# A change to a kernel

A Trainium2 kernel in Tile. Each change is traced through the code before it is run; then its result is given, and at the end why.

## The inputs

From the reference program:

~~~python
D_MODEL = 1024
BATCH = 1
SEQ = 512
DEPTH = 1
CHUNK = 64
Q_BLOCK = 128
MLA_HEADS = 8
MLA_NOPE = 64
MLA_ROPE = 32
MLA_QK = MLA_NOPE + MLA_ROPE
MLA_V = 64
Q_LORA = 256
KV_LORA = 128
ROPE_BASE = 10000.0
CA_HEADS = 8
CA_HEAD_DIM = 64
LEFT_CHUNKS = 8
BAND = (LEFT_CHUNKS + 1) * CHUNK
MAX_REL = 256
MLA_WIDTH = MLA_HEADS * MLA_V
CA_WIDTH = CA_HEADS * CA_HEAD_DIM
IN_WIDTHS = (Q_LORA, KV_LORA, MLA_ROPE, CA_WIDTH, CA_WIDTH, CA_WIDTH, D_MODEL, D_MODEL)
IN_WIDTH = Q_LORA + KV_LORA + MLA_ROPE + 3 * CA_WIDTH + 2 * D_MODEL
N_GROUPS = 4
EXPERTS_PER_GROUP = 8
N_EXPERTS = N_GROUPS * EXPERTS_PER_GROUP
TOP_K = 2
EXPERT_FF = 256
NORM_EPS = 1e-6
NEG_INF = -1e30
N_MOD = 6
DEPTH_2 = 2
N_HEADS = 8
HEAD_DIM = D_MODEL // N_HEADS
IDX_HEADS = 8
IDX_DIM = 64
IDX_TOPK_MAX = 256
N_KV_GROUPS = 2
HEADS_PER_GROUP = N_HEADS // N_KV_GROUPS
CMP_LEN = 32
CMP_STRIDE = 16
CMP_HID = 256
SLC_BLK = 64
N_SLC_MAX = 16
WIN = 512
D_FF = 4 * D_MODEL
REL_BUCKETS = 32
Q_BLK = 128
def setup_inputs(seed=0):
    out = dict(first_inputs(seed))
    for name, value in second_inputs(seed + 1).items():
        if name != "x":
            out[name + "_2"] = value
    return out
def setup_inputs(seed=0):
    import zlib
    import numpy as np
    out = dict(_drawn_inputs(seed))
    spreads = {}
    factors = {'g_mix': 2.709,
     'g_q': 6.94,
     'g_kv': 2.857,
     'b_re': 3.14,
     'g_attn_2': 3.684,
     'g_mlp_2': 5.001,
     'a_g_q_lat_2': 4.937,
     'a_g_kv_lat_2': 8.0,
     'a_g_k_idx_2': 5.03,
     'g_kv_shared_2': 41.803,
     'cmp_pos_k_2': 5.766,
     'g_final_2': 31.525,
     'cmp_pos_v_2': 8.0}
    for name, (base, spread) in spreads.items():
        noise = np.random.default_rng([zlib.crc32(name.encode()), seed]).standard_normal(out[name].shape)
        drawn = base * np.exp(spread * noise) if base else spread * noise
        out[name] = __import__('jax').numpy.asarray(drawn.astype(out[name].dtype))
    for name, factor in factors.items():
        out[name] = (out[name] * factor).astype(out[name].dtype)
    return out
~~~

## The kernel

This version passes the check below. Parts that the changes do not touch are left out, as marked.

~~~python
import math
import numpy as np
import concourse.bass as bass
import concourse.tile as tile
from concourse import mybir
F32 = mybir.dt.float32
F32R = mybir.dt.float32r
I32 = mybir.dt.int32
AF = mybir.ActivationFunctionType
OP = mybir.AluOpType
AX = mybir.AxisListType
T = 512
D = 1024
KD = 8
# ... lines 15 to 18 left out
class Ctx:
    pass
class Kern:
    def __init__(self, tc, A, out, dbg=None, stop=None):
        self.tc = tc
        self.nc = tc.nc
        self.A = A
# ... lines 26 to 33 left out
    def dump(self, name, tile_ap):
        if name in self.dbg:
            self.nc.sync.dma_start(self.dbg[name], tile_ap)
# ... lines 37 to 39 left out
    def mm(self, ps, l, r, start, stop):
        self.nc.tensor.matmul(ps, lhsT=l, rhs=r, start=start, stop=stop)
# ... lines 42 to 45 left out
    def split(self, src, hi, lo, scale=None, pool=False):
        nc = self.nc
        if scale is None:
            nc.scalar.copy(hi, src)
        else:
            nc.scalar.activation(out=hi, in_=src, func=AF.Copy, scale=scale)
        if pool:
            return nc.gpsimd.tensor_tensor(out=lo, in0=src, in1=fv(hi), op=OP.subtract)
        if scale is None:
            return nc.vector.tensor_tensor(out=lo, in0=src, in1=fv(hi), op=OP.subtract)
        return nc.vector.scalar_tensor_tensor(out=lo, in0=src, scalar=scale, in1=fv(hi), op0=OP.mult, op1=OP.subtract)
    def wload(self, name, c, pool=False):
# ... lines 58 to 60 left out
        shape = list(raw.shape)
        hi = self.wp.tile(shape, F32R, tag="wh", name="wh", bufs=2)
        lo = self.wp.tile(shape, F32R, tag="wl", name="wl", bufs=2)
        self.split(raw, hi, lo, pool=pool)
        return hi, lo
    def preload(self, name, c, pool=False):
        self.ahead[name, c] = self.wload(name, c, pool)
    def wraw(self, name, c):
        src = self.A[name][c]
        raw = self.wp.tile(list(src.shape), F32, tag="wr", name="wr", bufs=self.nwr)
        self.nc.sync.dma_start(raw, src)
        return raw
    def bank(self, tag, shape=(128, T)):
        pool = {"mm": self.pmm, "s": self.pss, "t": self.pst, "o": self.pso}[tag]
        return pool.tile(list(shape), F32, tag=tag, name=tag)
    def proj_gen(self, name, blocks, xh, xl, evac, banks=("mm",), hooks=(), half=False):
        pend = []
        hold = max([n for n, _ in hooks], default=-1)
        blocks = list(blocks)
        for n, b in enumerate(blocks):
            hi, lo = self.wload(name, b)
            if n + 1 < len(blocks):
                self.preload(name, blocks[n + 1])
            kk, m = hi.shape[1], hi.shape[2]
            ps = self.bank(banks[n % len(banks)])
            for k in range(kk):
                self.mm3(ps[:m], hi[:, k], lo[:, k], xh[k], xl[k], k == 0, k == kk - 1)
                if half and 2 * (k + 1) == kk:
                    yield
            pend.append((b, ps))
            for at, f in hooks:
                if at == n:
                    f()
            if n >= hold:
                for x in pend:
                    evac(*x)
                pend = []
            yield
# ... lines 99 to 111 stand in the diff
        nc.vector.tensor_tensor(out=t2, in0=t2, in1=v, op=OP.mult)
        nc.vector.tensor_scalar(t2, t2, -0.5, 1.5, op0=OP.mult, op1=OP.add)
        nc.vector.tensor_tensor(out=y, in0=y, in1=t2, op=OP.mult)
    def sums(self, sqs, rows=128):
        ps = self.bank("o", (128, 4 * len(sqs)))
        for j, sq in enumerate(sqs):
# ... lines 118 to 126 stand in the diff
        return nat, self.bcast_rows(nat)
    def bcast_rows(self, nat):
        nc = self.nc
        dg = self.rbp.tile([128, 4, 128], F32, tag="dg", name="dg", bufs=1)
        nc.vector.tensor_tensor(out=dg, in0=self.ident.unsqueeze(1).broadcast_to((128, 4, 128)),
                                in1=nat.unsqueeze(2).broadcast_to((128, 4, 128)), op=OP.mult)
        pb = self.bank("o")
        self.mm(pb, self.ones, dg.rearrange("p a b -> p (a b)"), True, True)
        rb = self.rbp.tile([128, T], F32, tag="rb", name="rb", bufs=3)
        nc.scalar.copy(rb, pb)
        return rb
    def square(self, acc, src, rows=128, scale=1.0, pool=False):
        nc = self.nc
        first = acc is None
        s = self.rbp.tile([128, T], F32, tag="sq", name="sq", bufs=4)
        nc.scalar.activation(out=s[:rows], in_=src, func=AF.Square, scale=scale)
        if first:
            return s
        (nc.gpsimd if pool else nc.vector).tensor_tensor(out=acc[:rows], in0=acc[:rows], in1=s[:rows], op=OP.add)
        return acc
    def sumsq(self, blocks, rows=128):
        acc = None
        for b in blocks:
            acc = self.square(acc, b, rows)
        return acc
    def norm(self, gain=None, both=None):
        st = Ctx()
        st.gain, st.both, st.acc, st.acc2, st.xh, st.xl = gain, both, None, None, [], []
        self.nx = st
        return st
    def norm_block(self, k):
        st, x = self.nx, self.xT[:, k]
        if st.gain is not None:
            st.xh.append(self.X("xh", F32R))
            st.xl.append(self.X("xl", F32R))
            self.split(x, st.xh[k], st.xl[k], st.gain[:, k:k + 1])
# ... lines 163 to 171 stand in the diff
        n = 128 * (i + 1)
        s = self.pss.tile([128, T], F32, tag="s", name="s")
        q = slice(128 * i, 128 * i + 128)
        self.mm(s[:, :n], qh[:, q], kh[:, :n], True, False)
        self.mm(s[:, :n], qh[:, q], kl[:, :n], False, False)
        self.mm(s[:, :n], ql[:, q], kh[:, :n], False, extra is None)
# ... lines 178 to 180 left out
    def softmax(self, i, s, master, gate=None):
# ... lines 182 to 184 left out
        p = self.ph.tile([128, T], F32, tag="p", name="p", bufs=self.np)
        mx = self.small.tile([128, 4], F32, tag="mx", name="mx", bufs=8)
        nc.vector.tensor_tensor_reduce(out=p[:, :n], in0=s[:, :n], in1=master[:, c0:c0 + n], scale=1.0, scalar=-3.0e38,
                                       op0=OP.add, op1=OP.max, accum_out=mx[:, 0:1])
        nc.vector.tensor_scalar(mx[:, 1:2], mx[:, 0:1], -1.0, None, op0=OP.mult)
        nc.scalar.activation(out=p[:, :n], in_=p[:, :n], func=AF.Exp, bias=mx[:, 1:2], accum_out=mx[:, 2:3])
# ... lines 191 to 193 left out
    def transp(self, i, p):
        nc = self.nc
        n = 128 * (i + 1)
        ps = self.pst.tile([128, T], F32, tag="t", name="t")
        for j in range(i + 1):
            b = slice(128 * j, 128 * j + 128)
            nc.tensor.transpose(ps[:, b], p[:, b], self.ident)
        pt = self.ph.tile([128, T], F32, tag="pt", name="pt", bufs=3)
        self.copy(pt[:, :n], ps[:, :n])
        return pt
# ... lines 204 to 209 left out
    def attend_pair(self, qs, ks, masters, vs, dst):
        o = self.pso.tile([128, T], F32, tag="o", name="o")
        for i in range(4):
            pts = []
            for e in range(2):
                s = self.scores(i, *qs[e], *ks[e])
                pts.append(self.transp(i, self.softmax(i, s, masters[e])))
# ... lines 217 to 221 left out
    def pipe(self, steps, lag):
        x, y = [], []
        for n in range(len(steps) + lag + 1):
            if n < len(steps):
                x.append(steps[n][0]())
            if lag <= n < len(steps) + lag:
                y.append(steps[n - lag][1](x[n - lag]))
            if n > lag:
                steps[n - lag - 1][2](y[n - lag - 1])
    def run(self):
        tc, nc, A = self.tc, self.nc, self.A
# ... lines 233 to 261 left out
    def pools(self, ctx):
        tc = self.tc
        pool = lambda name, bufs, **kw: ctx.enter_context(tc.tile_pool(name=name, bufs=bufs, **kw))
        PS = dict(space=bass.MemoryType.PSUM)
        self.const = pool("const", 1)
        self.small = pool("small", 4)
        self.rbp = pool("rbp", 2)
        self.ar = pool("ar", 1)
# ... lines 270 to 273 left out
    def phase(self, name):
        return self.tc.tile_pool(name=name, bufs=1)
    def X(self, name, dt=F32):
        return self.ar.tile([128, T], dt, tag="x", name=name, bufs=40)
    def XS(self, name, n, dt=F32):
        return [self.X(f"{name}{i}", dt) for i in range(n)]
    def O(self, name, dt=F32):
        return self.ar.tile([128, T], dt, tag="o", name=name, bufs=8)
    def R(self, name):
        return self.ar.tile([128, KD, T], F32, tag="r", name=name, bufs=1)
    def P(self, tag, bufs, dt=F32):
        return self.ph.tile([128, T], dt, tag=tag, name=tag, bufs=bufs)
    def setup(self):
        nc, A, c = self.nc, self.A, self.const
# ... lines 288 to 291 left out
        self.ones = c.tile([128, 128], F32, name="ones")
# ... lines 293 to 300 left out
    def trig(self):
        nc, A = self.nc, self.A
        R = slice(64, 128)
# ... lines 304 to 323 left out
        ps = self.bank("o", (128, 128))
        for _ in range(n):
            self.mm(ps, self.ones, self.ones, True, True)
    def ada_gen(self, groups):
        nc, cact = self.nc, self.cact
        for g in groups:
            acc = self.ph.tile([128, T], F32, tag="ada", name="ada", bufs=1)
# ... lines 331 to 346 left out
    def start(self):
        nc, A = self.nc, self.A
# ... lines 349 to 361 left out
        with self.phase("start") as self.ph:
# ... lines 363 to 385 left out
            nat = self.nat_rstd(ps, D)
# ... lines 387 to 408 left out
    def pair_steps(self, prep, evac, at=1, lag=1):
# ... lines 410 to 434 left out
    def block1_mixer(self):
        nc, A = self.nc, self.A
# ... lines 437 to 442 left out
        with self.phase("mla") as self.ph:
# ... lines 444 to 458 left out
            R = slice(64, 128)
# ... lines 460 to 467 left out
            def values(c):
                hi, lo = self.wload("w_vb", c)
# ... lines 470 to 476 left out
            nat = self.small.tile([128, 8], F32, tag="nat8", name="nat8")
# ... lines 478 to 489 left out
            scale = 96.0 ** -0.5
# ... lines 491 to 505 left out
            kbuf = [(self.X("kh", F32R), self.X("kl", F32R)) for _ in range(3)]
            kbuf.append((self.P("kh", 1, F32R), self.P("kl", 1, F32R)))
# ... lines 508 to 511 left out
            def prep(hp):
                if hp % 2 == 0:
                    self.split(self.wraw("w_uq", hp // 2), wq, wql)
                pk = self.bank("mm")
                w = slice(128 * hp, 128 * hp + 128)
                self.mm3(pk, wk[:, w], wkl[:, w], lath[2], latl[2], True, True)
                qs, ks, vs = [], [], []
                for e in range(2):
                    h = 2 * hp + e
                    kh, kl = kbuf[h % 4]
                    self.split(pk[64 * e:64 * e + 64], kh[0:64], kl[0:64])
                    pq = self.bank("mm")
                    w = slice(128 * (h % 4), 128 * (h % 4) + 128)
# ... lines 525 to 527 left out
                    self.mul(qf, pq, mq)
                    nc.vector.tensor_tensor(out=qf[64:96], in0=qf[64:96], in1=qf[96:128], op=OP.add)
                    qh, ql = self.O("qh", F32R), self.O("ql", F32R)
                    self.split(qf[0:96], qh[0:96], ql[0:96], pool=True)
                    qs.append((qh[0:96], ql[0:96]))
                    ks.append((kh[0:96], kl[0:96]))
                    vs.append([v[:, 64 * h:64 * h + 64] for v in va])
                return qs, ks, [mask0, mask0], vs
            def ev_in(b, ps):
                if b < 6:
                    ev_qk(b + 2, ps)
                else:
                    g = self.X("gate")
                    nc.scalar.activation(out=g, in_=ps, func=AF.Tanh, scale=0.5)
                    gate.append(g)
            proj = self.proj_gen("w_in", range(14), hh, hl, ev_in, half=True)
# ... lines 544 to 546 left out
            for _ in ada:
                pass
        ob = [self.O(f"ob{i}") for i in range(4)]
        oh, ol = [None] * 8, [None] * 8
        def split_o(i, o):
            oh[i], ol[i] = self.X("oh", F32R), self.X("ol", F32R)
            self.split(o, oh[i], ol[i])
        self.np = 6
        with self.phase("band") as self.ph:
            def prep(hp):
                qh, ql, kh, kl = [self.X("qkb", F32R) for _ in range(4)]
                self.split(qkb[:, hp], qh, ql)
                self.split(qkb[:, 4 + hp], kh, kl)
                qs, ks, vs, ms = [], [], [], []
                for e in range(2):
                    h = 2 * hp + e
                    m = self.P("ms", 4)
                    nc.sync.dma_start(m, A["rel_bias"][h])
                    nc.gpsimd.memset(m[0:64, 448:512], NEG)
                    r = slice(64 * e, 64 * e + 64)
                    qs.append((qh[r], ql[r]))
                    ks.append((kh[r], kl[r]))
                    ms.append(m)
                    vs.append([v[:, 64 * h:64 * h + 64] for v in vb])
# ... lines 571 to 574 left out
            for g in self.fillers:
                for _ in g:
                    pass
# ... lines 578 to 581 left out
        with self.phase("mixout") as self.ph:
            self.preload("w_in", 14)
            for i, o in enumerate(oa + ob):
                split_o(i, o)
            xT = self.xT = self.R("xT")
            nc.sync.dma_start(xT, A["x"].rearrange("k p t -> p k t"))
            mh, ml = [], []
            gb = []
            def ev_gate(b, ps):
                g = self.P("gb", 2)
                nc.scalar.activation(out=g, in_=ps, func=AF.Tanh, scale=0.5)
                gb.append(g)
            for m in range(8):
                self.preload("w_oab", m)
                self.proj_tr("w_in", [14 + m], hh, hl, ev_gate)
                hi, lo = self.wload("w_oab", m)
                self.preload(*(("w_in", 15 + m) if m < 7 else ("w_out", 0)))
                part = []
                for e in range(2):
                    ps = self.bank("s")
                    for k in range(4):
                        self.mm3(ps, hi[:, 4 * e + k], lo[:, 4 * e + k], oh[4 * e + k], ol[4 * e + k], k == 0, k == 3)
                    t = self.P("mt", 4)
                    nc.vector.scalar_tensor_tensor(out=t, in0=(gate[m], gb[m])[e], scalar=1.0, in1=ps, op0=OP.add, op1=OP.mult)
                    part.append(t)
                nc.vector.tensor_tensor(out=part[0], in0=part[0], in1=part[1], op=OP.add)
                mh.append(self.O("mh", F32R))
                ml.append(self.P("ml", 8, F32R))
# ... lines 610 to 619 stand in the diff
        n = shape[-1]
        v = self.ph.tile(shape, F32, tag="fo", name="fo", bufs=2)
        nc.vector.scalar_tensor_tensor(out=v, in0=is_, scalar=-64.0, in1=iota, op0=OP.mult, op1=OP.add)
        m = self.ph.tile(shape[:2], F32, tag="fm", name="fm", bufs=2)
        nc.vector.tensor_reduce(out=m, in_=v, axis=AX.X, op=OP.min)
        oh = self.ph.tile(shape, F32, tag=name, name=name, bufs=1)
        nc.vector.tensor_tensor(out=oh, in0=v, in1=m.unsqueeze(2).broadcast_to(shape), op=OP.is_equal)
        return oh
    def moe_prelude(self):
# ... lines 629 to 633 left out
        wr, ws = [self.X(n)[:, 0:288].rearrange("p (k e) -> p k e", e=36) for n in ("wrout", "wshift")]
        nc.sync.dma_start(wr, self.A["w_route"])
        br = self.vec("b_route")
        self.mul(ws, wr, mod[:, 24:32].unsqueeze(2).broadcast_to((128, KD, 36)))
        self.mul(wr, wr, a2.unsqueeze(2).broadcast_to((128, KD, 36)))
        pb = self.bank("o", (128, 36))
        for k in range(KD):
            self.mm(pb, self.ones, ws[:, k], k == 0, k == KD - 1)
        nc.vector.tensor_tensor(out=br, in0=br, in1=pb, op=OP.add)
        self.wr, self.br = wr, br
        self.dgA, self.shrow = self.XS("dgA", 2), self.XS("shrow", 2)
        for half in range(2):
            d = self.X("dgS")
            pt = self.bank("t")
            for k in range(4):
                b = slice(128 * k, 128 * k + 128)
                j = 4 * half + k
                nc.gpsimd.tensor_scalar(self.dgA[half][:, b], self.ident, a2[:, j:j + 1], 1.0, op0=OP.mult, op1=OP.mult)
# ... lines 652 to 680 stand in the diff
            return ph.tile([128, 4], F32, name=name)
        def bc(ap, n):
            return ap.unsqueeze(2).broadcast_to((128, 4, n))
        def soft(src, n, name):
            m = t4(name + "m")
            nc.vector.tensor_reduce(out=m, in_=src, axis=AX.X, op=OP.max)
            e = tl(name + "e", n)
            nc.vector.tensor_tensor(out=e, in0=src, in1=bc(m, n), op=OP.subtract)
            nc.scalar.activation(out=e, in_=e, func=AF.Exp)
# ... lines 690 to 694 left out
        def best(e, n, name):
            mx = t4(name + "x")
            nc.vector.tensor_reduce(out=mx, in_=e, axis=AX.X, op=OP.max)
            is_ = tl(name + "i", n)
            nc.vector.tensor_tensor(out=is_, in0=e, in1=bc(mx, n), op=OP.is_equal)
            return self.first_onehot(is_, io[:, 0:n].unsqueeze(1).broadcast_to((128, 4, n)), [128, 4, n], name), mx
        ge = soft(lg[:, :, 0:4], 4, "g")
        yield
        goh, gmx = best(ge, 4, "go")
        prod = ph.tile([128, 4, 4, 8], F32, name="prod")
        el = lg[:, :, 4:36].rearrange("p t (g e) -> p t g e", g=4)
        es = tl("es", 8)
        for t in range(4):
            nc.vector.tensor_tensor(out=prod[:, t], in0=el[:, t], in1=goh[:, t].unsqueeze(2).broadcast_to((128, 4, 8)), op=OP.mult)
            nc.vector.tensor_reduce(out=es[:, t], in_=prod[:, t].rearrange("p g e -> p e g"), axis=AX.X, op=OP.add)
        ee = soft(es, 8, "e")
        yield
        o1, m1 = best(ee, 8, "o1")
        ee2 = tl("ee2", 8)
        nc.vector.scalar_tensor_tensor(out=ee2, in0=o1, scalar=-4.0, in1=ee, op0=OP.mult, op1=OP.add)
        o2, m2 = best(ee2, 8, "o2")
        R = []
        for j, oh in enumerate((o1, o2)):
            r = ph.tile([128, 4, 4, 8], F32, name=f"R{j}")
            for t in range(4):
# ... lines 720 to 734 stand in the diff
        nc.vector.tensor_tensor(out=gw, in0=gw, in1=gmx, op=OP.mult)
        den = t4("den")
        nc.vector.tensor_tensor(out=den, in0=m1, in1=m2, op=OP.add)
        nc.vector.reciprocal(den, den)
        nc.vector.tensor_tensor(out=den, in0=den, in1=gw, op=OP.mult)
        wts = ph.tile([128, 4, 2], F32, name="wts")
        nc.vector.tensor_tensor(out=wts[:, :, 0], in0=m1, in1=den, op=OP.mult)
        nc.vector.tensor_tensor(out=wts[:, :, 1], in0=m2, in1=den, op=OP.mult)
        cw = tl("cw", 32)
        tmp = tl("tmp32", 32)
# ... lines 745 to 750 stand in the diff
        cnt = ph.tile([128, 32], F32, name="cnt")
        nc.vector.tensor_copy(cnt, ps[:, 4])
        nb = ph.tile([128, 32], F32, name="nb")
        nc.vector.tensor_scalar(nb, cnt, 64.0, None, op0=OP.is_gt)
        for j in range(2, 8):
            nc.vector.scalar_tensor_tensor(out=nb, in0=cnt, scalar=64.0 * j, in1=nb, op0=OP.is_gt, op1=OP.add)
        inc = [ph.tile([128, 32], F32, name=f"inc{j}") for j in range(2)]
        cur = nb
        for j, s in enumerate((1, 2, 4, 8, 16)):
            nx = inc[j % 2]
            nc.vector.tensor_copy(nx[:, 0:s], cur[:, 0:s])
            nc.vector.tensor_tensor(out=nx[:, s:], in0=cur[:, s:], in1=cur[:, :32 - s], op=OP.add)
            cur = nx
        eb = ph.tile([1, 16, 32], F32, name="eb")
        nc.vector.tensor_tensor(out=eb, in0=cur[0:1].unsqueeze(1).broadcast_to((1, 16, 32)),
                                in1=io[0:1, 0:16].unsqueeze(2).broadcast_to((1, 16, 32)), op=OP.is_le)
# ... lines 767 to 770 left out
        nc.vector.tensor_scalar(npair, io[0:1, 0:8], 2.0, 2.0, op0=OP.mult, op1=OP.add)
        nc.vector.tensor_tensor(out=npair, in0=npair, in1=cur[0:1, 31:32].broadcast_to((1, 8)), op=OP.is_lt)
        nc.vector.tensor_reduce(out=ebs[:, 16:17], in_=npair, axis=AX.X, op=OP.add)
        ids = ph.tile([1, 17], I32, name="ids")
        nc.vector.tensor_copy(ids, ebs)
        yield
        so = ph.tile([128, 32], F32, name="so")
        nc.vector.tensor_tensor(out=so, in0=cur, in1=nb, op=OP.subtract)
        nc.vector.tensor_scalar(so, so, 64.0, -64.0, op0=OP.mult, op1=OP.add)
        slot = tl("slot", 32)
        nc.vector.tensor_tensor(out=slot, in0=pos, in1=so.unsqueeze(1).broadcast_to((128, 4, 32)), op=OP.add)
        ov = tl("ov", 32)
        nc.vector.tensor_scalar(ov, pos, 64.0, None, op0=OP.is_ge)
        nc.vector.scalar_tensor_tensor(out=slot, in0=slot, scalar=1.0, in1=ov, op0=OP.add, op1=OP.mult)
        oslot = ph.tile([128, 4, 2], F32, name="oslot")
        for j in range(2):
# ... lines 787 to 795 stand in the diff
        gu, dn = [], []
        for c in range(4):
            w = self.ph.tile([128, 2, 512], F32, tag="wm", name="wm", bufs=12)
            nc.sync.dma_start(w, self.A["w_gu"][s, c].rearrange("a p k n -> p (a k) n"))
            gu += [w[:, 0], w[:, 1]]
        for f in range(2):
            w = self.ph.tile([128, 2, 512], F32, tag="wm", name="wm", bufs=12)
            nc.sync.dma_start(w.rearrange("p h n -> p (h n)"), self.A["w_dn"][s, f].rearrange("a p n -> p (a n)"))
            dn.append(w)
        return gu, lambda f, half: dn[f][:, half]
    def load_expert_parts(self, e):
        nc = self.nc
        s = bass.ds(e, 1)
        gu, dn = [], []
        for k in range(KD):
            gu.append(self.X("wx"))
            nc.sync.dma_start(gu[k], self.A["w_gu"][s, k // 2][:, :, k % 2].rearrange("a p n -> p (a n)"))
        for f in range(2):
            for half in range(2):
                dn.append(self.X("wx"))
                nc.sync.dma_start(dn[-1], self.A["w_dn"][s, f][:, :, 512 * half:512 * half + 512].rearrange("a p n -> p (a n)"))
        return gu, lambda f, half: dn[2 * f + half]
    def up(self, st, q, load):
        nc, ph = self.nc, self.ph
        ws = [load(e) for e in st.es[q]]
        ps = self.bank("s")
        c0 = 128 * q
        for k in range(KD):
            for e in range(2):
                self.mm(ps[64 * e:64 * e + 64], st.xg[k][:, c0 + 64 * e:c0 + 64 * e + 64], ws[e][0][k], k == 0, k == KD - 1)
        hid = ph.tile([128, 256], F32, tag="hid", name="hid", bufs=2)
        nc.scalar.activation(out=hid, in_=ps[:, 0:256], func=AF.Silu)
        nc.vector.tensor_tensor(out=hid, in0=hid, in1=ps[:, 256:512], op=OP.mult)
        return ws, hid
    def down(self, st, q, ws, hid):
        nc, ph = self.nc, self.ph
        pt = self.bank("o", (128, 2, 128))
        for f in range(2):
            nc.tensor.transpose(pt[:, f], hid[:, 128 * f:128 * f + 128], self.ident)
        ht = ph.tile([128, 2, 128], F32, tag="ht", name="ht", bufs=2)
        nc.scalar.copy(ht, pt)
        yh, yl = [], []
        for half in range(2):
            py = self.bank("t")
            for f in range(2):
                for e in range(2):
                    self.mm(py[64 * e:64 * e + 64], ht[:, f, 64 * e:64 * e + 64], ws[e][1](f, half), f == 0, f == 1)
            h, l = [(self.O, self.X)[half](n, F32R) for n in ("yh", "yl")]
            self.split(py, h, l, st.ws[q])
            yh.append(h)
            yl.append(l)
        st.ys.append((yh, yl))
    def gather(self, st, parts):
        n = st.n
        for j in parts:
            ps = self.bank("mm", (128, 2, 256))
            for e in range(2):
                k = 2 * j + e
                for t in range(4):
                    for part in range(2):
                        src = self.h2n[part][t][k // 4][:, 128 * (k % 4):128 * (k % 4) + 128]
                        self.mm(ps[:, e, :n], src, st.d[:, t, :n], t == 0 and part == 0, t == 3 and part == 1)
            g = self.X("xg").rearrange("p (e n) -> p e n", e=2)
            self.nc.scalar.copy(g[:, :, :n], ps[:, :, :n])
            st.xg += [g[:, 0], g[:, 1]]
    def untranspose(self, st):
        nc = self.nc
        for q in range(len(st.es)):
            pt = self.bank("t")
            for t in range(4):
                nc.tensor.transpose(pt[:, 128 * t:128 * t + 128], st.dc[:, t, 128 * q:128 * q + 128], self.ident)
            dt = self.X("dt", F32R)
            nc.vector.tensor_scalar(dt, pt, 0.0, None, op0=OP.not_equal)
            w = self.small.tile([128, 1], F32, tag="cws", name="cws", bufs=4)
            junk = self.X("junk")
            nc.scalar.activation(out=junk, in_=pt, func=AF.Copy, accum_out=w)
            st.dts.append(dt)
            st.ws.append(w)
    def scatter(self, st, ks, done=None):
        nc = self.nc
        n = len(st.ys)
        for k in ks:
            ps = self.bank("mm")
            for i in range(n):
                for part in range(2):
                    self.mm(ps, st.ys[i][part][k // 4][:, 128 * (k % 4):128 * (k % 4) + 128], st.dts[i], i == 0 and part == 0, i == n - 1 and part == 1)
            nc.vector.scalar_tensor_tensor(out=self.xT[:, k], in0=ps, scalar=self.mod[:, 40 + k:41 + k], in1=self.xT[:, k], op0=OP.mult, op1=OP.add)
            if done:
                done(k)
# ... lines 885 to 899 stand in the diff
        return st
    def over_unit(self, oslot, ids):
        nc, ph, wts = self.nc, self.ph, self.rt.wts
        es = [nc.values_load(ids[0:1, j:j + 1], engines=[mybir.EngineType.SP], min_val=0, max_val=31) for j in range(2)]
        st = self.unit([es], 128)
        for t in range(4):
            a, b = st.d[:, t, 0:128], st.dc[:, t, 0:128]
            c = ph.tile([128, 128], F32, tag="oc", name="oc", bufs=2)
            for j, x in enumerate((b, c)):
                nc.vector.tensor_scalar(x, self.io, oslot[:, t, j:j + 1], wts[:, t, j:j + 1], op0=OP.is_equal, op1=OP.mult)
            nc.vector.tensor_tensor(out=b, in0=b, in1=c, op=OP.add)
            c = ph.tile([128, 128], F32, tag="oc", name="oc", bufs=2)
            nc.vector.tensor_scalar(c, self.io, oslot[:, t, 0:1], None, op0=OP.is_equal)
            nc.vector.scalar_tensor_tensor(out=a, in0=self.io, scalar=oslot[:, t, 1:2], in1=c, op0=OP.is_equal, op1=OP.add)
        return st
    def moe(self, done=None):
        nc, A, ph, xT = self.nc, self.A, self.ph, self.xT
# ... lines 917 to 932 stand in the diff
        os2 = ph.tile([128, 4, 2], F32, name="os2")
        ids2 = ph.tile([1, 16], I32, name="ids2")
        nc.vector.tensor_copy(os2, r.oslot)
        nc.vector.tensor_copy(ids2, r.ids[:, 0:16])
        with self.tc.For_i(0, n, 1):
            nc.vector.tensor_scalar(os2, os2, -128.0, None, op0=OP.add)
# ... lines 939 to 952 stand in the diff
            self.untranspose(st)
            nxt = None
            if j + 1 < len(units):
                u = units[j + 1]
                nxt = self.over_unit(r.oslot, r.ids) if u is None else self.base_unit(u)
            for q in range(m):
                x = self.up(st, q, self.load_expert)
                if nxt is not None:
                    self.gather(nxt, range(4 // m * q, 4 // m * (q + 1)))
                self.down(st, q, *x)
                if prev is not None:
                    self.scatter(prev, range(KD // m * q, KD // m * (q + 1)))
            prev, st = st, nxt
        if done:
            self.norm_dsa()
        self.scatter(prev, range(KD), done)
        for k in range(KD):
            self.dump2("x2", k, xT[:, k])
    def mul(self, out, a, b):
        self.nc.vector.tensor_tensor(out=out, in0=a, in1=b, op=OP.mult)
    def bias_master(self, h):
        m = self.O("ms")
        self.nc.sync.dma_start(m, self.A["rel_bias_2"][h])
        self.nc.gpsimd.affine_select(out=m, in_=m, pattern=[[-1, T]], compare_op=OP.is_ge, fill=NEG, base=384, channel_multiplier=1)
        return m
    def pv(self, o, i, v, pt, start, stop):
        for j in range(i + 1):
            self.mm(o[:, 128 * i:128 * i + 128], v[j], pt[:, 128 * j:128 * j + 128], start and j == 0, stop and j == i)
    def norm_dsa(self):
        gf = self.vec("g_final")
        ga = self.vec("g_attn0")
        self.mul(ga, ga, gf)
        self.norm(ga, gf)
        self.gf = gf
    def dsa(self):
        nc, A, xT, small = self.nc, self.A, self.xT, self.small
        st = self.nx
# ... lines 990 to 994 left out
        def s4(name, n=4):
            return small.tile([128, n], F32, tag=name, name=name, bufs=1)
# ... lines 997 to 1000 left out
        def ev(b, ps):
            if b < 2:
                nc.scalar.activation(out=cq[b], in_=ps, func=AF.Copy, scale=gq[:, b:b + 1])
                self.split(cq[b], cqh[b], cql[b])
# ... lines 1005 to 1008 left out
        r1, r2, rr, rr2 = s4("r1"), s4("r2"), s4("rr"), s4("rr2")
        def norms():
            ps = self.sums([st.acc, st.acc2])
            self.col_rstd(ps[:, 0:4], r1, D)
            t = s4("r2v")
            self.mul(t, r1, r1)
            self.mul(t, t, ps[:, 4:8])
            self.col_rstd(t, r2, D)
            self.mul(rr, r1, r2)
            self.mul(rr2, rr, rr)
# ... lines 1019 to 1024 left out
        ps = self.sums([sq["q"], sq["v"]])
        pk = self.sums([sq["k"]], 64)
        v, f = s4("fv", 12), s4("f", 12)
        for j, (src, n) in enumerate(((ps[:, 0:4], 256.0), (ps[:, 4:8], 128.0), (pk, 64.0))):
            nc.vector.scalar_tensor_tensor(out=v[:, 4 * j:4 * j + 4], in0=src, scalar=1.0 / n, in1=rr2, op0=OP.mult, op1=OP.mult)
        self.col_rstd(v, f, 1.0)
        self.mul(f.rearrange("p (a t) -> p a t", t=4), f.rearrange("p (a t) -> p a t", t=4), rr.unsqueeze(1).broadcast_to((128, 3, 4)))
# ... lines 1032 to 1036 left out
        for b in range(4):
            ps = self.bank(("mm", "s")[b % 2])
            w = slice(128 * b, 128 * b + 128)
            for k in range(2):
                self.mm3(ps, wqi[:, k, w], wqil[:, k, w], cqh[k], cql[k], k == 0, k == 1)
            self.split(ps, qih[b], qil[b])
        nc.vector.scalar_tensor_tensor(out=ki[0:64], in0=ki[0:64], scalar=gk[0:64], in1=rki[0:64], op0=OP.mult, op1=OP.mult)
        kih, kil = self.X("kih", F32R), self.X("kil", F32R)
        ins = self.split(ki[0:64], kih[0:64], kil[0:64])
# ... lines 1046 to 1049 left out
        nc.vector.scalar_tensor_tensor(out=wf, in0=rr, scalar=512.0 ** -0.5, in1=fq, op0=OP.mult, op1=OP.mult)
        pt = self.bank("o", (128, 4, 8))
        for t in range(4):
            nc.tensor.transpose(pt[:, t], w8[0:8, 128 * t:128 * t + 128], self.ident[0:8, 0:8])
        nc.vector.tensor_tensor(out=wi, in0=pt, in1=wf.unsqueeze(2).broadcast_to((128, 4, 8)), op=OP.mult)
        with self.tc.issue_after(ins.ins):
            for k in range(KD):
                nc.vector.scalar_tensor_tensor(out=xT[:, k], in0=xT[:, k], scalar=self.gf[:, k:k + 1], in1=rb1, op0=OP.mult, op1=OP.mult)
# ... lines 1058 to 1061 left out
        scs, acc = {}, {}
        def index_step(i, h):
            n = 128 * (i + 1)
            def a():
                s = self.bank("s")
                r = slice(64 * (h % 2), 64 * (h % 2) + 64)
                q = slice(128 * i, 128 * i + 128)
# ... lines 1069 to 1071 left out
                dw = self.ph.tile([128, 128], F32, tag="dw", name="dw", bufs=4)
                nc.gpsimd.tensor_scalar(dw, self.ident, wi[:, i, h:h + 1], 1.0, op0=OP.mult, op1=OP.mult)
                return rl, dw
            def c(x):
                if h == 0:
                    acc[i] = self.bank("o")
                self.mm(acc[i][:, :n], x[1], x[0][:, :n], h == 0, h == 7)
# ... lines 1079 to 1109 left out
        self.split(kf, kvh, kvl, pool=True)
# ... lines 1111 to 1117 left out
        def query_step(h):
            def a():
                hi, lo = wq[h // 4]
# ... lines 1121 to 1143 left out
        pt = self.bank("t")
# ... lines 1145 to 1193 left out
    def mlp(self, l):
        nc, xT = self.nc, self.xT
        st = self.nx
# ... lines 1197 to 1206 left out
        def hook2():
# ... lines 1208 to 1212 left out
            for t in range(4):
                for half in range(2):
                    pt = self.bank("t")
# ... lines 1216 to 1220 left out
        for q in range(4):
# ... lines 1222 to 1230 left out
            up = self.proj_gen(f"w_up{l}", range(8 * q, 8 * q + 8), xh, xl, ev_up)
# ... lines 1232 to 1262 left out
        nc.sync.dma_start(gf, bass.AP(tensor=g.tensor, offset=g.offset, ap=[[0, 128], [1, D]]))
        ss = self.small.tile([128, 8], F32, tag="ssf", name="ssf")
# ... lines 1265 to 1279 left out
    def shared_kv(self):
        nc, A, ph = self.nc, self.A, self.ph
        st = self.nx
# ... lines 1283 to 1293 left out
        pos = ph.tile([128, 2, 32], F32, name="pos")
        nc.sync.dma_start(pos, A["cmp_pos"])
        self.proj_tr("w_kv", [0, 1, 2, 3], xh, xl, ev, banks=("mm", "s"), hooks=((0, self.norm_nat), (1, self.norm_rb)))
        ss = []
        for j in range(2):
            s = ph.tile([128, 32, 2, 32], F32, tag="st", name="st", bufs=2)
# ... lines 1300 to 1320 left out
        def values(j):
            w = [self.wload("w_kvv", 2 * j + c) for c in range(2)]
            for t in range(4):
                ps = self.bank("mm")
                s = slice(128 * t, 128 * t + 128)
                for k in range(KD):
                    hi, lo = w[k // 4]
# ... lines 1328 to 1330 left out
        pt = self.bank("t", (128, 2, 128))
# ... lines 1332 to 1359 left out
    def nsa(self, rb, kc, vc, kh, kl, vs):
        nc, A, xT, ph = self.nc, self.A, self.xT, self.ph
# ... lines 1362 to 1384 left out
        pt = self.bank("o", (128, 4, 24))
# ... lines 1386 to 1409 left out
        def step(h, n):
            g, i, br = h // 4, n // 2, n % 2
# ... lines 1412 to 1470 left out
def constants():
    vec = np.zeros((128, 4), np.float32)
    half = 16
# ... lines 1474 to 1480 left out
    io = np.broadcast_to(np.arange(128, dtype=np.float32)[None], (128, 128))
# ... lines 1482 to 1488 left out
def prep(inp):
# ... lines 1490 to 1522 left out
    gu = np.concatenate([g["w_gate"][0], g["w_up"][0]], axis=2)
# ... lines 1524 to 1569 left out
~~~

## The check

Each version is built for the chip and then run in the instruction-level simulator with its race detector on. The run must end, and the outputs must be finite and agree with the reference within bounds. A version can fail by a data race, a semaphore race, a deadlock, NaN or inf, wrong values, a read of memory that it has not written, or a refusal by the build. The simulator fills memory that was never written with NaN and refuses most reads of bytes that still belong to an earlier tile. Tile gives a tile its slot at its first write; tiles of one tag take their slots in the order in which the code first writes them, while other ready work may be reordered; a deadlock over slots is found when the kernel is built.

## Change 1, to the kernel above

~~~diff
--- before.py
+++ after.py
@@ -99,13 +99,16 @@
     def proj_tr(self, *a, **kw):
         for _ in self.proj_gen(*a, **kw):
             pass
-    def col_rstd(self, ss, y, n):
+    def col_rstd(self, ss, y, n, exp=False):
         nc = self.nc
         w = ss.shape[-1]
         v = self.small.tile([128, w], F32, tag="rv", name="rv")
         t = self.small.tile([128, w], F32, tag="rt", name="rt")
         nc.vector.tensor_scalar(v, ss, 1.0 / n, EPS, op0=OP.mult, op1=OP.add)
         nc.scalar.activation(out=t, in_=v, func=AF.Sqrt)
+        if exp:
+            e = self.small.tile([128, w], F32, tag="rexp", name="rexp", bufs=1)
+            nc.scalar.activation(out=e, in_=t, func=AF.Exp, scale=-1.0)
         nc.vector.reciprocal(y, t)
         t2 = self.small.tile([128, w], F32, tag="rt2", name="rt2")
         nc.vector.tensor_tensor(out=t2, in0=y, in1=y, op=OP.mult)
@@ -118,9 +121,9 @@
             for t in range(4):
                 self.mm(ps[:, 4 * j + t:4 * j + t + 1], sq[:rows, 128 * t:128 * t + 128], self.ones[:rows, 0:1], True, True)
         return ps
-    def nat_rstd(self, ps, n):
+    def nat_rstd(self, ps, n, exp=False):
         nat = self.small.tile([128, 4], F32, tag="nat", name="nat")
-        self.col_rstd(ps, nat, n)
+        self.col_rstd(ps, nat, n, exp)
         return nat
     def rstd(self, sq, n, rows=128):
         nat = self.nat_rstd(self.sums([sq], rows), n)
@@ -163,9 +166,9 @@
         st.acc = self.square(st.acc, x)
         if st.both is not None:
             st.acc2 = self.square(st.acc2, x, scale=st.both[:, k:k + 1], pool=True)
-    def norm_nat(self):
+    def norm_nat(self, exp=False):
         st = self.nx
-        st.nat = self.nat_rstd(self.sums([st.acc]), D)
+        st.nat = self.nat_rstd(self.sums([st.acc]), D, exp)
     def norm_rb(self):
         self.nx.rb = self.bcast_rows(self.nx.nat)
     def scores(self, i, qh, ql, kh, kl, extra=None):
@@ -610,10 +613,13 @@
                 self.split(part[0], mh[m], ml[m], 0.5)
             self.moe_prelude()
             self.norm()
+            pl = self.pl = [self.bank(g, (128, 36)) for g in ("s", "s", "t", "t")]
             def ev_out(b, ps):
                 nc.vector.scalar_tensor_tensor(out=xT[:, b], in0=ps, scalar=mod[:, 16 + b:17 + b], in1=xT[:, b], op0=OP.mult, op1=OP.add)
                 self.dump2("x1", b, xT[:, b])
                 self.norm_block(b)
+                for t in range(4):
+                    self.mm(pl[t], xT[:, b, 128 * t:128 * t + 128], self.wr[:, b], b == 0, b == 7)
             self.proj_tr("w_out", range(8), mh, ml, ev_out)
     def first_onehot(self, is_, iota, shape, name):
         nc = self.nc
@@ -652,29 +658,36 @@
                 nc.gpsimd.tensor_scalar(d[:, b], self.ident, mod[:, 24 + j:25 + j], 1.0, op0=OP.mult, op1=OP.mult)
                 self.mm(pt[:, b], self.ones, d[:, b], True, True)
             nc.scalar.copy(self.shrow[half], pt)
-    def tokens_natural(self, rn):
+    def tokens_natural(self):
         nc = self.nc
         out = self.h2n = ([[None] * 2 for _ in range(4)], [[None] * 2 for _ in range(4)])
-        for half in range(2):
-            for t in range(4):
-                pt = self.bank(("t", "s")[t % 2])
-                for k in range(4):
-                    b = slice(128 * k, 128 * k + 128)
-                    self.mm(pt[:, b], self.xT[:, 4 * half + k, 128 * t:128 * t + 128], self.dgA[half][:, b], True, True)
-                h = self.X("h2")
-                nc.vector.scalar_tensor_tensor(out=h, in0=pt, scalar=rn[:, t:t + 1], in1=self.shrow[half], op0=OP.mult, op1=OP.add)
-                hi, lo = self.X("h2h", F32R), self.X("h2l", F32R)
-                self.split(h, hi, lo, pool=True)
-                out[0][t][half], out[1][t][half] = hi, lo
-                yield
+        parts = [(half, t) for half in range(2) for t in range(4)]
+        def products(n):
+            half, t = parts[n]
+            pt = self.bank(("mm", "mm", "s", "t")[n % 4])
+            for k in range(4):
+                b = slice(128 * k, 128 * k + 128)
+                self.mm(pt[:, b], self.xT[:, 4 * half + k, 128 * t:128 * t + 128], self.dgA[half][:, b], True, True)
+            return pt
+        ps = [products(0), products(1)]
+        yield
+        for n, (half, t) in enumerate(parts):
+            if n > 1:
+                ps.append(products(n))
+            h = self.X("h2")
+            nc.vector.scalar_tensor_tensor(out=h, in0=ps[n], scalar=self.nx.nat[:, t:t + 1], in1=self.shrow[half], op0=OP.mult, op1=OP.add)
+            hi, lo = self.X("h2h", F32R), self.X("h2l", F32R)
+            self.split(h, hi, lo, pool=True)
+            out[0][t][half], out[1][t][half] = hi, lo
+            yield
     def route(self, rn, pl):
         nc, ph, st = self.nc, self.ph, self.rt
         io = self.vec("k_iota")
         tri = ph.tile([128, 128], F32, name="tri")
         nc.sync.dma_start(tri, self.A["k_tri"])
         lg = ph.tile([128, 4, 36], F32, name="lg")
-        self.mul(lg, pl, rn.unsqueeze(2).broadcast_to((128, 4, 36)))
-        nc.vector.tensor_tensor(out=lg, in0=lg, in1=self.br.unsqueeze(1).broadcast_to((128, 4, 36)), op=OP.add)
+        for t in range(4):
+            nc.vector.scalar_tensor_tensor(out=lg[:, t], in0=pl[t], scalar=rn[:, t:t + 1], in1=self.br, op0=OP.mult, op1=OP.add)
         def tl(name, n):
             return ph.tile([128, 4, n], F32, name=name)
         def t4(name):
@@ -720,15 +733,17 @@
                 nc.vector.tensor_tensor(out=r[:, t], in0=goh[:, t].unsqueeze(2).broadcast_to((128, 4, 8)),
                                         in1=oh[:, t].unsqueeze(1).broadcast_to((128, 4, 8)), op=OP.mult)
             R.append(r.rearrange("p t g e -> p t (g e)"))
-        rr = tl("rr", 32)
-        nc.vector.tensor_tensor(out=rr, in0=R[0], in1=R[1], op=OP.add)
+        rr = ph.tile([128, 5, 32], F32, name="rr5")
+        cum = ph.tile([128, 5, 32], F32, name="cum")
+        nc.gpsimd.memset(rr[:, 4], 0.0)
+        nc.gpsimd.memset(cum[:, 0], 0.0)
+        nc.vector.tensor_tensor(out=rr[:, 0:4], in0=R[0], in1=R[1], op=OP.add)
         ps = self.bank("o", (128, 5, 32))
+        self.mm(ps, tri, rr, True, False)
         for t in range(4):
-            for u in range(t):
-                self.mm(ps[:, t], self.ones, rr[:, u], u == 0, False)
-            self.mm(ps[:, t], tri, rr[:, t], t == 0, True)
-        for t in range(4):
-            self.mm(ps[:, 4], self.ones, rr[:, t], t == 0, t == 3)
+            nc.vector.tensor_tensor(out=cum[:, t + 1], in0=cum[:, t], in1=rr[:, t], op=OP.add)
+        self.mm(ps, self.ones, cum, False, True)
+        rr = rr[:, 0:4]
         yield
         gw = total(ge, "gw")
         nc.vector.reciprocal(gw, gw)
@@ -745,6 +760,9 @@
         nc.vector.tensor_tensor(out=cw, in0=R[0], in1=bc(wts[:, :, 0], 32), op=OP.mult)
         nc.vector.tensor_tensor(out=tmp, in0=R[1], in1=bc(wts[:, :, 1], 32), op=OP.mult)
         nc.vector.tensor_tensor(out=cw, in0=cw, in1=tmp, op=OP.add)
+        yield
+        st.pos, st.cw = tl("pos1", 32), cw
+        nc.vector.scalar_tensor_tensor(out=st.pos, in0=ps[:, 0:4], scalar=1.0, in1=rr, op0=OP.add, op1=OP.mult)
         yield
         pos = tl("pos", 32)
         nc.vector.tensor_copy(pos, ps[:, 0:4])
@@ -787,9 +805,7 @@
             nc.vector.tensor_tensor(out=tmp, in0=slot, in1=R[j], op=OP.mult)
             nc.vector.tensor_reduce(out=oslot[:, :, j], in_=tmp, axis=AX.X, op=OP.add)
         nc.vector.tensor_scalar(oslot, oslot, -1.0, None, op0=OP.add)
-        nc.vector.scalar_tensor_tensor(out=pos, in0=pos, scalar=1.0, in1=rr, op0=OP.add, op1=OP.mult)
-        nc.vector.tensor_scalar(pos, pos, -1.0, None, op0=OP.add)
-        st.pos, st.cw, st.oslot, st.wts, st.ids = pos, cw, oslot, wts, ids
+        st.oslot, st.wts, st.ids = oslot, wts, ids
     def load_expert(self, e):
         nc = self.nc
         s = bass.ds(e, 1) if not isinstance(e, int) else slice(e, e + 1)
@@ -885,15 +901,18 @@
     def unit(self, es, n):
         st = Ctx()
         st.es, st.n, st.xg, st.ys, st.dts, st.ws = es, n, [], [], [], []
-        st.d = self.ph.tile([128, 4, 256], F32R, tag="d", name="d", bufs=1)
-        st.dc = self.ph.tile([128, 4, 256], F32, tag="dc", name="dc", bufs=1)
+        if n == 256:
+            st.d = self.ph.tile([128, 4, n], F32R, tag="d", name="d", bufs=1)
+            st.dc = self.ph.tile([128, 4, n], F32, tag="dc", name="dc", bufs=1)
+        else:
+            st.d, st.dc = [self.O(a, t).rearrange("p (t n) -> p t n", t=4) for a, t in (("d", F32R), ("dc", F32))]
         return st
     def base_unit(self, u):
         nc, r = self.nc, self.rt
         st = self.unit([[4 * u, 4 * u + 1], [4 * u + 2, 4 * u + 3]], 256)
         s4 = lambda ap: ap.rearrange("p t (e s) -> p t e s", e=4)
         f = (128, 4, 4, 64)
-        io = self.io[:, 0:64].unsqueeze(1).unsqueeze(1).broadcast_to(f)
+        io = self.io[:, 1:65].unsqueeze(1).unsqueeze(1).broadcast_to(f)
         x = slice(4 * u, 4 * u + 4)
         nc.vector.tensor_tensor(out=s4(st.d), in0=io, in1=r.pos[:, :, x].unsqueeze(3).broadcast_to(f), op=OP.is_equal)
         nc.vector.tensor_tensor(out=s4(st.dc), in0=s4(fv(st.d)), in1=r.cw[:, :, x].unsqueeze(3).broadcast_to(f), op=OP.mult)
@@ -917,16 +936,18 @@
         io = self.io = ph.tile([128, 128], F32, name="io128")
         nc.sync.dma_start(io, A["k_iota2"])
         r = self.rt = Ctx()
-        pl = self.bank("mm", (128, 4, 36))
-        for t in range(4):
-            for k in range(KD):
-                self.mm(pl[:, t], xT[:, k, 128 * t:128 * t + 128], self.wr[:, k], k == 0, k == KD - 1)
-        self.norm_nat()
-        rn = self.nx.nat
-        nat = self.tokens_natural(rn)
-        for _ in self.route(rn, pl):
+        nat = self.tokens_natural()
+        next(nat)
+        self.norm_nat(exp=True)
+        route = self.route(self.nx.nat, self.pl)
+        while not hasattr(r, "pos"):
+            next(route)
             next(nat, None)
         for _ in nat:
+            pass
+        st = self.base_unit(0)
+        self.gather(st, range(4))
+        for _ in route:
             pass
         self.dump("cw", r.cw)
         n = nc.values_load(r.ids[0:1, 16:17], min_val=0, max_val=7)
@@ -939,14 +960,14 @@
             t = ph.tile([1, 16], I32, name="idst")
             nc.vector.tensor_copy(t[:, 0:14], ids2[:, 2:16])
             nc.vector.tensor_copy(ids2[:, 0:14], t[:, 0:14])
-            st = self.over_unit(os2, ids2)
-            self.gather(st, range(4))
-            self.untranspose(st)
-            self.down(st, 0, *self.up(st, 0, self.load_expert_parts))
-            self.scatter(st, range(KD))
+            for x in (r.pos, r.cw, r.oslot):
+                nc.vector.tensor_copy(x, x)
+            so = self.over_unit(os2, ids2)
+            self.gather(so, range(4))
+            self.untranspose(so)
+            self.down(so, 0, *self.up(so, 0, self.load_expert_parts))
+            self.scatter(so, range(KD))
         units = [0, None] + list(range(1, 8))
-        st = self.base_unit(0)
-        self.gather(st, range(4))
         prev = None
         for j, u in enumerate(units):
             m = len(st.es)
~~~

### Trace

1. The diff in order.
- `col_rstd`, `nat_rstd` and `norm_nat` gain `exp`. With it, an Exp writes a `small` tile with tag `rexp`, bufs=1.
- `block1_mixer`: four tiles `pl` (128,36) from banks "s","s","t","t". `ev_out` adds four matmuls per block from `xT[:, b]` and `self.wr[:, b]`.
- `tokens_natural`: products move to banks ("mm","mm","s","t"), two issued before the first yield, scalar from `self.nx.nat`.
- `route`: `lg` is built per t from `pl[t]`. `rr` becomes `rr5` [128,5,32] with a new `cum`. The count matmuls collapse to two. `pos1` is set early, and the old in-place `pos` rewrite goes.
- `unit`: n=128 takes `d` and `dc` from tag "o" of `ar`. `base_unit` compares with `io[:, 1:65]`.
- `moe`: the logits block goes, route and nat interleave, unit 0 is built and gathered before the loop, and three self copies enter the loop.

2. Exp in `col_rstd`. `t` is the output of the Sqrt, so it is written before the Exp reads it. The input is -sqrt(v) with v at least EPS, so the result is finite and below 1. `e` has no reader, so it cannot alter values. The reciprocal still reads `t`. Both reads follow the single write to `t` and Tile orders them. Other callers pass no `exp`. Closed.

3. `pl` in `ev_out`. Who writes `self.wr`? `self.moe_prelude()` stands before `pl`, and it loads `wr` and multiplies it by `a2`. At b=0, `xT[:, 0]` is updated by the `scalar_tensor_tensor` before the matmul reads it. b=0 starts each `pl[t]`, b=4 adds, b=7 stops. Four groups are open at once; the Trainium skill says a starting matmul clears the written bits of its whole bank. Each `pl[t]` is a separate tile and PSUM tiles are padded to a bank, so no group clears another. Matmuls for the w_out projection use "mm" by default, again another bank.

4. Can the slots for `pl` block? They need two live "s" and two live "t" tiles. The pool sizes are in left-out lines. `tokens_natural` holds two "mm" tiles, products 0 and 1, and `sums` twice in `dsa` holds two "o" tiles. Eight banks therefore leave at most four for "s" and "t", and 2/2 fits. Earlier "s" users are read by the `mt` instructions, and the "t" users of `moe_prelude` by `nc.scalar.copy(self.shrow[half], pt)`, all written before the first `pl` write. The printed lines show no "s" or "t" request between there and route. The exact split is unseen, so a small doubt remains.

5. `tokens_natural` by hand. The first `next(nat)` issues products 0 and 1 in the two "mm" slots; they read `xT` and `dgA`, no `nat`. Then `norm_nat` uses "o" and sets `nx.nat`. The first `next(route)` runs the four `lg` reads of `pl`. Next nat: n=0 reads ps[0], n=1 reads ps[1]. n=2 asks for "s", released by the `lg` read of pl[0]. n=3 asks for "t", released by pl[2]. n=4 takes the "mm" slot of ps[0], already consumed; n=7 takes "t". No circular wait: `lg` depends on `nat`, `pl` and `br` only. `lg`'s operands are one PSUM tensor, a [P,1] scalar and SBUF `br`, legal for VectorE.

6. Counts. `rr[:, 4]` and `cum[:, 0]` are zeroed by gpsimd, the rest is written by the vector adds. `self.mm(ps, tri, rr, True, False)` gives 160 columns, one bank. t=0 writes cum[1]=rr0; t=3 writes cum[4]=rr0+rr1+rr2+rr3. Column group 0 becomes tri·rr0, group 2 tri·rr2 + ones·(rr0+rr1), group 4 is 0 + ones·total. These equal the removed nested loops. Every byte of `cum` has a writer before the second matmul. The sums are small integers, exact in fp32.

7. Position. Before: (ps+1)*rr-1 matched against 0..63. Now `pos1` is (ps+1)*rr, matched against columns 1..64 of `io`, whose row is `np.arange(128)`. A chosen token with count 0 gives 1 and matches the first slot; count 63 gives 64, the last; count 64 gives 65, none. Unchosen gives 0, no match. Same rows. `slot` and `ov` use the untouched `pos` copied from `ps`, so removing the rewrite leaves `oslot` alone. `ps` stays in "o" until `cnt` is read, and the intervening gather uses "mm".

8. Generator order. `while not hasattr(r, "pos")` ends at the yield after `st.pos, st.cw`, where `r` is `self.rt`. nat is then drained, so `h2n` is complete before `gather`. `route` continues afterwards and sets `oslot`, `wts`, `ids` before `values_load`.

9. X slots across the loop, 40 in all. Live: `h2n` 16, unit 0's `xg` 4 (new), `so` `xg` 4, `dt` 1, so 25. `load_expert_parts` wants 12 per expert: expert 0 brings 37, expert 1's first three bring 40. Does the fourth block for ever? The matmuls at k=0 need only gu[0] of both experts, which are loaded; they free two slots, then k=1 and k=2 free four more, so gu[3]..gu[7] follow, and later steps free room for the 4 `dn` tiles. After `up` 25+8=33 remain. It advances.

10. O slots, 8 in all. `d` and `dc` are 4·128·4 = 2048 bytes, exactly an O tile. In the loop: d, dc, yh, yl = 4. At j=0: over unit 2 plus unit 0's four = 6. At j=1, `d` is freed by its gather; 4 + `dc` + 2 stays under 8. At j=3 two base units hold 4+4=8 with no over tile left. Fits. Unit 0's `d`/`dc` live in `ph` and the loop no longer touches those tags, so `dc` survives for `untranspose`.

11. Self copies `nc.vector.tensor_copy(x, x)`. The Trainium skill warns that partial overlap breaks in the two-port mode because the second port runs half a pattern ahead. Here source and destination coincide exactly, so each element is rewritten only by its own value. The earlier reads by `base_unit(0)` are vector reads tracked by Tile. With zero trips the values stand.

12. The riskiest new access is `pl` holding "s" and "t" from w_out into route; it is closed by the `lg` reads that precede products(2). Second is the X pressure in the loop, closed by the k=0 matmuls. Space grows by roughly 1.3 KiB. No fault was found, and a pass is forecast.

Verdict before the run: it passes the check (chance of passing: 83 in 100).

### Result

The version deadlocked.

~~~text
DeadlockException: Deadlock detected!
Tile wm_4796 (needed by I-4797, InstDMACopy from kernel.py::815) is waiting for a slot of tag 'wm' (without tag= or offset=, a tile's tag is its name) of pool 'moe' (bufs=12); all of that tag's slots are held by wm_4691, wm_4693, wm_4695, wm_4697, wm_4699, wm_4701, wm_4703, wm_4705, wm_4707, wm_4709, wm_4711, wm_4713.
Tile xg_4429 (needed by I-4343, BassTileLoopBlock from kernel.py::958) is waiting for a slot of tag 'x' of pool 'ar' (bufs=40); only 20 of that tag's slots are held (by h2h_4033, h2h_4064, h2h_4119, h2h_4146, h2h_4159, h2h_4170, h2h_4181, h2h_4192, h2l_4034, h2l_4065, h2l_4120, h2l_4147, h2l_4160, h2l_4171, h2l_4182, h2l_4193, xg_4217, xg_4236, xg_4255, xg_4274), but this control-flow block can't start until as many are free as its body uses.
If the tiles on a line above must be live at the same time, raise bufs= for their tag or give some of them another tag.
  line 1587, in kernel: with tile.TileContext(nc) as tc:
~~~

## Trying a fix

The loop block cannot start until `x` has enough free slots for its body. The message counts 20 of 40 held: 16 `h2h`/`h2l` tiles and four `xg`; so 20 free are too few. The earlier version started this loop beside the same 16, so 24 suffice. Moving `self.gather(st, range(4))` before `For_i` added the four `xg`. Their last readers are unit 0's `up` calls, written after the loop; the twelve held `wm` and waiting `wm_4796` are likely its prefetched weights, stuck behind it. Step 9 let slots free up during the body; the block needs them beforehand. This repair keeps unit 0's `xg` out of `x`. Tag `o` has that tile size and eight slots: four `xg` plus the body's `d`, `dc`, `yh`, `yl`. It keeps the early gather and adds no space.

~~~diff
--- before.py
+++ after.py
@@ -862,5 +862,5 @@
             yl.append(l)
         st.ys.append((yh, yl))
-    def gather(self, st, parts):
+    def gather(self, st, parts, new=None):
         n = st.n
         for j in parts:
@@ -872,5 +872,5 @@
                         src = self.h2n[part][t][k // 4][:, 128 * (k % 4):128 * (k % 4) + 128]
                         self.mm(ps[:, e, :n], src, st.d[:, t, :n], t == 0 and part == 0, t == 3 and part == 1)
-            g = self.X("xg").rearrange("p (e n) -> p e n", e=2)
+            g = (new or self.X)("xg").rearrange("p (e n) -> p e n", e=2)
             self.nc.scalar.copy(g[:, :, :n], ps[:, :, :n])
             st.xg += [g[:, 0], g[:, 1]]
@@ -947,5 +947,5 @@
             pass
         st = self.base_unit(0)
-        self.gather(st, range(4))
+        self.gather(st, range(4), self.O)
         for _ in route:
             pass
~~~

Only the 16 `h2n` tiles stay in `x` across the loop, as before the change. The risk moves to `o`: four `xg` and four body tiles fill all eight slots. After the loop, `xg`, the over unit's `d` and `dc`, and the first `yh`/`yl` make eight again; the second `up` frees `xg` before the second `down` needs more. An `o` tile in a left-out line, or a hidden second fault, could still fail it. Chance of passing: 80 in 100.

The patched version passed the check.

The run confirms that unit 0's `xg` in `x` kept the loop from starting; it was not run on a chip. It bears out that 24 free slots suffice, though not the exact number that the body uses, which lies above 20. The `wm` line went too, although no line of that tag was changed, which bears out that it followed from the same block. The message also names a larger `bufs=` for the tag, which was not tried, so keeping unit 0's `xg` out of `x` is one repair and is not shown to be the only one. The patch cures the fault: the early gather stays before the loop, and no explicit dependency is added. It gives up spare room in `o`, now full while the loop runs by the printed lines.

## Why change 1 failed

The printed message gives the rule: a control-flow block does not start until enough slots of a tag are free for its body. This body writes 32 tiles of `x`, and 24 free slots let it start. Reuse inside the body does not let the block start with only 20 free. Before the change, unit 0 was built and gathered after the loop, so its tiles were not yet written when the loop asked for room.

On a chip. The build stops while the instructions are being ordered, so no program exists and nothing reaches a chip.

The trace in hindsight. Step 9 failed. It visited the right tag and the right new holders, "unit 0's `xg` 4 (new)", but filled all 40 slots and then let the body proceed: "they free two slots, then k=1 and k=2 free four more". That took slots to be granted one at a time, with no room reserved at the start of the loop. It also never asked when unit 0's `xg` could be freed.

Its "25+8=33 remain" after `up` is wrong too: the loop unit's four `xg` are finished by then, giving 29. Step 12 repeated the error with "closed by the k=0 matmuls".

Step 10 found that tag `o` had room. The patched version uses that room, and its pass bears out that unit 0's `xg` fit there beside the loop's tiles.

To carry over. When a change leaves a tile held across a control-flow block, for instance by moving its first write ahead of a loop while its readers stay behind it, count all the slots of its tag that are held there. As the message puts it, the block can't start until as many are free as its body uses, even where the body would take them only step by step.
